# A change to a kernel

A Trainium2 kernel in raw Bass. Each change is traced through the code before it is run; then its result is given, and at the end why.

## The inputs

From the reference program:

~~~python
D_MODEL = 1024
BATCH = 1
SEQ = 512
DEPTH = 1
N_MEM = 256
GDN_HEADS = 8
GDN_DK = 128
GDN_DV = 128
GDN_KW = GDN_HEADS * GDN_DK
GDN_VW = GDN_HEADS * GDN_DV
SHORT_CONV = 4
CHUNK = 64
CONV_CH = D_MODEL
CONV_WIDTH = 31
XATTN_HEADS = 4
XATTN_HD = D_MODEL // XATTN_HEADS
D_FF = 2816
QKV_W = 2 * GDN_KW + GDN_VW
IN_SIZES = (QKV_W, GDN_VW, GDN_HEADS, GDN_HEADS, 2 * CONV_CH, 2 * D_MODEL)
IN_WIDTH = QKV_W + GDN_VW + 2 * GDN_HEADS + 2 * CONV_CH + 2 * D_MODEL
DN_ALPHA = (2 * DEPTH) ** 0.25
DN_BETA = (8 * DEPTH) ** -0.25
LN_EPS = 1e-5
RMS_EPS = 1e-6
_first_inputs = first_inputs
_narrow_inputs = first_inputs
D_MIX = 2 * D_MODEL
SSD_WIDTH = D_MIX // 2
SSD_HEAD_DIM = 64
SSD_HEADS = SSD_WIDTH // SSD_HEAD_DIM
SSD_GROUPS = 2
SSD_HPG = SSD_HEADS // SSD_GROUPS
SSD_STATE = 128
SSD_CONV = 5
SSD_CHUNK = 64
XBC_WIDTH = SSD_WIDTH + 2 * SSD_GROUPS * SSD_STATE
HG_WIDTH = D_MIX - SSD_WIDTH
HG_EXPAND = 128
HG_HEADS = HG_WIDTH // HG_EXPAND
HG_DK = HG_EXPAND
def setup_inputs(seed=0):
    out = dict(first_inputs(seed))
    for name, value in second_inputs(seed + 1).items():
        if name != "x":
            out[name + "_2"] = value
    for name, value in third_inputs(seed + 2).items():
        if name != "x":
            out[name + "_3"] = value
    return out
def setup_inputs(seed=0):
    import zlib
    import numpy as np
    out = dict(_drawn_inputs(seed))
    spreads = {}
    factors = {'d_skip_2': 62.518, 'e_sgu_ln_b_3': 2.696}
    for name, (base, spread) in spreads.items():
        noise = np.random.default_rng([zlib.crc32(name.encode()), seed]).standard_normal(out[name].shape)
        drawn = base * np.exp(spread * noise) if base else spread * noise
        out[name] = __import__('jax').numpy.asarray(drawn.astype(out[name].dtype))
    for name, factor in factors.items():
        out[name] = (out[name] * factor).astype(out[name].dtype)
    return out
~~~

## The kernel

This version passes the check below. Parts that the changes do not touch are left out, as marked.

~~~python
import math
from contextlib import ExitStack
from itertools import zip_longest
import concourse.bass as bass
from concourse import mybir
F32 = mybir.dt.float32
U32 = mybir.dt.uint32
ALU = mybir.AluOpType
ACT = mybir.ActivationFunctionType
AX = mybir.AxisListType.X
MUL, ADD, SUB, MAX, MIN = ALU.mult, ALU.add, ALU.subtract, ALU.max, ALU.min
TOK = 512
NT = 4
# ... lines 14 to 37 left out
        self.dry, self.at, self.count = True, {}, {}
# ... lines 39 to 44 left out
        self.at[step] = (sem, self.count[sem.name])
# ... lines 46 to 54 left out
        self.name, self.e, self.at, self.seen, self.latest = name, eng, at, {}, (None, 0)
# ... lines 56 to 65 left out
    def wait_ge(self, sem, value):
        if sem is not None and self.seen.get(sem.name, 0) < value:
            self.seen[sem.name] = value
            self.e.wait_ge(sem, value)
    def inc(self, sem, *step):
        self.at.add(sem, 1, step)
        self.latest = self.at.at[step]
        return sem
    def also(self, *step):
        self.at.at[step] = self.latest
    def fence(self, *step):
        self.at.at[("fence", self.name, *step)] = self.latest
class Turns:
# ... lines 79 to 81 left out
    def only(self, which):
        self.turn = tuple(which)
# ... lines 84 to 90 left out
        before = self.user.get(k)
# ... lines 92 to 99 left out
class Tiles:
    def __init__(self, aps):
        self.aps = aps
    def __call__(self, k):
        return self.aps[k]
class Gemm:
    def __init__(self, name, W, c0, nf, nk, X, ready, tok=False, among=None):
        self.among = among
        self.name, self.W, self.c0, self.nf, self.nk, self.X, self.ready = name, W, c0, nf, nk, X, ready
        self.tok = tok
# ... lines 110 to 115 left out
def run(steps):
    for _ in steps:
        pass
# ... lines 119 to 125 left out
def assemble(nc, ctx, io, out):
    at = Marks()
    def sb(name, shape):
        return ctx.enter_context(nc.sbuf_tensor(name, shape, F32))
    sem = {}
# ... lines 131 to 143 left out
    t512 = [t[:, 0:TOK] for t in T]
    small = sb("small", [128, 64])
    cols = 53215 - NCON * 128 - NPAR - NROW - 4 * 2048 - 8 * 516 - 64 - 64
    main = sb("main", [128, cols])[:, :]
    PS = [ctx.enter_context(nc.psum_tensor(f"ps{i}", [128, 512], F32))[:, :] for i in range(8)]
    banks, weights = Turns(8), Turns(4)
    def mem(at_, tiles, width=TOK):
        return View(main[:, at_:at_ + tiles * width].rearrange("p (a b) -> p a b", b=width))
# ... lines 152 to 156 left out
    def par(name, k=0):
        return params[:, PCOL[name] + k:PCOL[name] + k + 1]
# ... lines 159 to 165 left out
    def bank(*step):
        return PS[banks.of.get(step, 0)]
# ... lines 168 to 171 left out
    def pe_pair(pe, g, j):
        s, m, n = sem["pe", "dense"], min(2, g.nf - j), g.X(0).shape[1]
        into = [banks.take(g.name, j + f, among=g.among) for f in range(m)]
        for kg in range(0, g.nk, 8):
            kk = min(8, g.nk - kg)
            slot, _ = weights.take(g, j, kg)
            wv = wbuf[slot][:, 0:kk * m * 128].rearrange("p (t n) -> p t n", t=kk)
            pe.wait_ge(*at("w", g.name, j, kg))
            for f in range(m):
                b, before = into[f]
                if kg == 0 and before:
                    pe.wait_ge(*at("out", *before))
                for k in range(kk):
                    pe.wait_ge(*at(*g.ready, kg + k))
                    i = pe.mm(PS[b][:, 0:n], wv[:, k, f * 128:(f + 1) * 128], g.X(kg + k),
                              start=kg + k == 0, stop=kg + k == g.nk - 1)
                    if k % 4 == 3 and k < kk - 1:
                        yield
                if kg + kk == g.nk:
                    i.then_inc(pe.inc(s, "mm", g.name, j + f), 1)
                else:
                    i.then_inc(pe.inc(s, "mm part", g.name, j + f, kg), 1)
                if f == m - 1:
                    pe.also("w used", g.name, j, kg)
                yield
# ... lines 197 to 205 left out
    def pe_gemm(pe, g):
        for j in range(0, g.nf, 2):
            yield from pe_pair(pe, g, j)
    def out_gemm(g, out_of):
        for j in range(0, g.nf, 2):
            yield from out_pair(g, j, out_of)
    def pe_tok(pe, g, first, ncols):
        s = sem["pe", "dense"]
        for j in range(first, ncols, 256):
            m = min(256, ncols - j)
            slot, _ = weights.take(g, j, m)
            wv = wbuf[slot][:, 0:g.nk * m].rearrange("p (t n) -> p t n", t=g.nk)
            pe.wait_ge(*at("w", g.name, j, m))
            for t in range(g.X.ap.shape[2] // 128):
                b, before = banks.take(g.name, t, j, among=g.among)
                if before:
                    pe.wait_ge(*at("out", *before))
                for k in range(g.nk):
                    pe.wait_ge(*at(*g.ready, k))
                    i = pe.mm(PS[b][:, 0:m], g.X.ap[:, k, t * 128:(t + 1) * 128], wv[:, k, :], start=k == 0,
                              stop=k == g.nk - 1)
                i.then_inc(pe.inc(s, "mm", g.name, t, j), 1)
                if 128 * (t + 1) == g.X.ap.shape[2]:
                    pe.also("w used", g.name, j, m)
                yield
    def sp_weights(sp):
        for (g, j, kg), slot, before in weights.order:
# ... lines 233 to 246 left out
    def input_here(name):
        weights.order.append(((name, 0, 0), None, None))
    def pe_sum(pe, name, aps, ready, lhsT=None):
        b, before = banks.take(*name)
# ... lines 251 to 257 left out
        b, before = banks.take("squares", name)
# ... lines 259 to 285 left out
    def act_squares(a, name, X, ready, nt, total=False):
# ... lines 287 to 298 left out
    def pe_ln(pe, name, X=None, ready=None, between=lambda pe: None):
# ... lines 300 to 305 left out
    def act_ln(a, name, X, g, bias, func=ACT.Identity, between=lambda a: None, later=lambda a: None):
        s = sem["act", "norm"]
        a.wait_ge(*at("mm", "mean", name))
        a.act(t512[0], bank("mean", name), ACT.Copy, scale=1.0 / D).then_inc(a.inc(s, "out", "mean", name), 1)
        between(a)
        act_squares(a, name, X, ("centred", name), 8)
        later(a)
        act_root(a, name, t512[4])
        for k in range(8):
            a.wait_ge(*at("scaled", name, k))
            a.act(X(k), X(k), func, bias=par(bias, k), scale=par(g, k)).then_inc(a.inc(s, "ln", name, k), 1)
    def dve_ln(v, name, X, ready, eps, between=lambda v: None):
# ... lines 318 to 327 left out
    def act_rms(a, name, X, ready, nt=8, out=None, bias=None, scale=None, total=False, rstd=t512[4]):
# ... lines 329 to 335 left out
    def dve_rms(v, name, X, ready, out, scale=None, eps=1e-6, nt=8, rstd=t512[4]):
# ... lines 337 to 361 left out
        b, before = banks.take("head", name, i)
# ... lines 363 to 379 left out
        a.act(tmp, tmp, ACT.Exp, scale=-1.0).then_inc(a.inc(s, "exp", name), 1)
        a.wait_ge(*at("exp", name))
        a.act(tmp, tmp, ACT.Ln, bias=1.0).then_inc(a.inc(s, "log", name), 1)
    X = mem(0, 8)
# ... lines 384 to 389 left out
    def pe_ffn(pe, name, n, ready, aside=()):
# ... lines 391 to 405 left out
    def dve_ffn(v, name, ready, total, aside=iter(())):
# ... lines 407 to 427 left out
    def pe_inverse(pe, s, name, x, MT, Dm, DT, fwd, n=4):
# ... lines 429 to 441 left out
        for m in LEVELS[1:]:
# ... lines 443 to 448 left out
            t.then_inc(pe.inc(s, "mm", "inv x", m, *name), 1)
# ... lines 450 to 455 left out
            pe.wait_ge(*at("out", "inv x", m, *name))
            if m > 2:
                pe.wait_ge(*at("out", "inv t", m, *name))
            if m < 64:
                for i in range(n):
                    t = pe.mm(one(PS[b], i), one(DT, i), one(x, i), start=True, stop=True)
                t.then_inc(pe.inc(s, "mm", "inv y", m, *name), 1)
                have = ("out", "inv y", m, *name)
                yield
            else:
# ... lines 466 to 468 left out
                t.then_inc(pe.inc(s, "mm", "inv y", m, *name), 1)
        yield
    def act_inverse(a, s, name, Dm, DT, n=4):
        yield
        a.wait_ge(*at("mm", "inv d", 1, *name))
        a.copy(Dm[:, 0:n * 128], bank("inv d", 1, *name)[:, 0:n * 128]).then_inc(
            a.inc(s, "out", "inv d", 1, *name), 1)
        yield
        for m in LEVELS[1:]:
            if m > 2:
                a.wait_ge(*at("mm", "inv t", m, *name))
                a.copy(DT[:, 0:n * 128], bank("inv t", m, *name)[:, 0:n * 128]).then_inc(
# ... lines 481 to 485 left out
    def start_inverse(v, s, name, MT, DT, fwd, n=4):
        v.tt(c3(DT), c3(MT), mid(const(("a" if fwd else "b") + "1"), n), MUL).then_inc(v.inc(s, "inv first", *name), 1)
        v.wait_ge(*at("inv first", *name))
        v.tt(c3(DT), mid(ident, n), c3(DT), SUB).then_inc(v.inc(s, "inv start", *name), 1)
    def dve_inverse(v, s, name, x, Dm, DT, fwd, n=4):
# ... lines 491 to 494 left out
        for m in LEVELS[1:]:
            mask = halves(const(("b" if fwd else "a") + str(m)), m, h)
            k = 64 // m
            own = lambda a: a[:, 0:w].rearrange("p (n g c b) -> p n g c b", n=n, c=2, b=m)[:, :, :, h, :]
            b = bank("inv x", m, *name)
            v.wait_ge(*at("mm", "inv x", m, *name))
# ... lines 501 to 504 left out
            t.then_inc(v.inc(s, "out", "inv x", m, *name), 1)
            yield
            b = bank("inv y", m, *name)
            v.wait_ge(*at("mm", "inv y", m, *name))
            if m < 64:
                o = halves(Dm[:, 0:w], m, h)
                v.wait_ge(*at("out", "inv d" if m == 2 else "inv y", m // 2, *name))
                v.tt(o, o, halves(b[:, 0:w], m, h), SUB).then_inc(v.inc(s, "out", "inv y", m, *name), 1)
                yield
            else:
                r = slice(64 * h, 64 * h + 64)
                o = halves(DT[r, 0:w], m, 1 - h)
                v.wait_ge(*at("out", "inv t", m, *name))
# ... lines 518 to 523 left out
    Yc, Q = mem(25840, 8), mem(4096, 24)
    pad4 = [mem(29936 + 516 * i, 1, 516)(0) for i in range(4)]
    GC = YC = mem(32000, 8)
# ... lines 527 to 535 left out
    G_gc = [Gemm(f"gc{f}", w_in, 7184 + 256 * f, 2, 8, X, x1) for f in range(4)]
# ... lines 537 to 547 left out
    def act_mod(a):
        a.act(cact, params[:, PCOL["c_2"]:PCOL["c_2"] + 8], ACT.Silu).then_inc(a.inc(sem["act", "mod"], "c act"), 1)
    def dve_mod_rows(v):
        for m in range(24):
# ... lines 552 to 554 left out
            if k:
                v.wait_ge(*at("mod", m - 3))
                t = v.stt(acc, MW[m % 7], cact[:, k:k + 1], acc, MUL, ADD)
# ... lines 558 to 562 left out
        b, before = banks.take("mod")
# ... lines 564 to 569 left out
    def dve_mod(v):
# ... lines 571 to 575 left out
        for o, k, n in ((48, 8, "norm_mix_w_2"), (56, 32, "norm_mlp_w_2")):
            v.stt(md[:, o:o + 8], md[:, k:k + 8], 1.0, params[:, PCOL[n]:PCOL[n] + 8], ADD, MUL).then_inc(
                v.inc(s, "mod scale", o), 1)
    def pe_mixers(pe):
        for j in range(0, 8, 2):
            run(pe_pair(pe, G_gate, j))
            run(pe_pair(pe, G_lin, j))
        b, before = banks.take("head sums", "qk", among=(0,))
        banks.only(range(1, 8))
        if before:
# ... lines 586 to 602 stand in the diff
        b, before = banks.take("head sums", "o1")
        if before:
            pe.wait_ge(*at("out", *before))
        for i in range(8):
            pe_head_sums(pe, "o1", b, i, t512[i], ("o square", i))
        for j in range(0, 8, 2):
            run(pe_pair(pe, G_z, j))
            for i in (j, j + 1):
                pe_head_spread(pe, "o1", i)
        run(pe_gemm(pe, G_ga))
        run(pe_gemm(pe, G_gout))
        run(pe_gemm(pe, G_mix))
        pe.fence("mix")
    def act_mixers(a):
        s = sem["act", "conv"]
        after(a, "ln1")
        for f in range(8):
# ... lines 620 to 622 left out
            a.act(G2(f % 2), bank("glu gate", f), ACT.Sigmoid).then_inc(a.inc(s, "out", "glu gate", f), 1)
        for f in range(8):
            for i in range(3):
# ... lines 626 to 631 left out
                a.copy(src[:, 3:515], bank(f"qkv{f}", i)).then_inc(a.inc(s, "out", f"qkv{f}", i), 1)
                a.wait_ge(*at("conv4", q))
                a.act(Q(q), t512[q % 4], ACT.Silu).then_inc(a.inc(s, "q", q), 1)
                if q < 16:
                    if q > 3:
# ... lines 637 to 653 stand in the diff
        a.wait_ge(*at("out", "ab", 3, 0))
        a.act(be, ab[:, :, 8:16], ACT.Sigmoid).then_inc(a.inc(s, "beta"), 1)
        act_gdn(a)
# ... lines 657 to 663 left out
        for f in range(8):
            a.wait_ge(*at("mm", "z", f))
            a.act(Z1(f), bank("z", f), ACT.Silu).then_inc(a.inc(s, "out", "z", f), 1)
        for f in range(8):
            a.wait_ge(*at("mm", "ga", f))
            a.act(GA(f), bank("ga", f), ACT.Sigmoid).then_inc(a.inc(s, "out", "ga", f), 1)
        a.fence("mix")
    def dve_mixers(v):
        s = sem["dve", "conv"]
# ... lines 673 to 676 left out
        def conv31(f):
            v.wait_ge(*at("out", "glu lin", f))
            v.wait_ge(*at("cp pad"))
            dve_conv(v, s, ("conv31", f), Yc(f), Cp(f), 31, lambda j: par("conv_dw_w", 8 * j + f),
                     bias=par("conv_dw_b", f))
        for f in range(8):
# ... lines 683 to 685 left out
            if f % 2:
                conv31(f // 2)
        for f in range(8):
            for i in range(3):
                q = 3 * f + i
                if q > 3:
# ... lines 692 to 699 stand in the diff
            v.wait_ge(*at("mm", "head", "qk", i))
            v.stt(Q(i), Q(i), 128 ** -0.5 if i < 8 else 1.0, bank("head", "qk", i), MUL, MUL).then_inc(
                v.inc(s, "out", "head", "qk", i), 1)
            v.also("q normed", i)
        def between(v):
# ... lines 705 to 709 left out
        dve_ln(v, "conv ln", Yc, ("conv31",), 1e-5, between)
# ... lines 711 to 713 left out
        v.stt(gl, gl, 0.0, ab_tmp, MAX, ADD).then_inc(v.inc(s, "gdn dt"), 1)
        v.wait_ge(*at("gdn dt"))
        v.wait_ge(*at("gdn a"))
        v.stt(gl, gl, -1.0, mid(g_al, 4), MUL, MUL).then_inc(v.inc(s, "gdn g"), 1)
# ... lines 718 to 721 left out
        for h in range(8):
            v.wait_ge(*at("mm", "head", "o1", h))
            v.stt(O1(h), O1(h), par("gdn_norm_g"), bank("head", "o1", h), MUL, MUL).then_inc(
# ... lines 725 to 758 left out
        b, before = banks.take("gdn e", c)
# ... lines 760 to 811 left out
    def dve_gdn_prepare(v, c):
# ... lines 813 to 825 left out
        v.stt(sm[:, 16:24], sm[:, 0:8], -1.0, be[:, c, :], MUL, MUL).then_inc(v.inc(s, "gdn nb", c), 1)
# ... lines 827 to 859 left out
    def pe_gdn_steps(pe, c):
# ... lines 861 to 863 left out
        for half in range(2):
# ... lines 865 to 881 left out
            pe.wait_ge(*at("out", "inv y", 64, "gdn", c, 0))
            pe.wait_ge(*at("out", "inv y", 64, "gdn", c, 1))
# ... lines 884 to 909 left out
    def act_gdn_steps(a, c):
        s = sem["act", "gdn"]
        ts_ = slice(c * 128, (c + 1) * 128)
        for half in range(2):
# ... lines 914 to 917 left out
            a.copy(vn_at.ap[:, hs, :], c3(bank("gdn vn", c, half))).then_inc(a.inc(s, "out", "gdn vn", c, half), 1)
            yield
            a.wait_ge(*at("mm", "gdn o", c, half))
            a.copy(O1.ap[:, hs, ts_], c3(bank("gdn o", c, half))).then_inc(a.inc(s, "out", "gdn o", c, half), 1)
# ... lines 922 to 925 left out
    def dve_gdn_steps(v, c):
# ... lines 927 to 929 left out
        for half in range(2):
# ... lines 931 to 942 left out
            if c < NT - 1:
                b = bank("gdn ds", c, half)
                v.wait_ge(*at("mm", "gdn ds", c, half))
                for i in range(4):
                    h = 4 * half + i
                    o = b[:, i * 128:(i + 1) * 128]
                    if c:
                        v.wait_ge(*at("gdn s", c - 1, h))
                        t = v.stt(S1(h), S1(h), EB.ap[:, h, 127:128], o, MUL, ADD)
# ... lines 952 to 963 left out
    def pe_gdn(pe):
        banks.only(range(2, 8))
        mixed(pe_gdn_prepare(pe, 0), pe_gemm(pe, G_cout), 2)
        banks.only(range(8))
        pe.fence("gdn first")
        gdn_rounds(pe, pe_gdn_prepare, pe_gdn_steps)
        input_here("after gdn")
    def act_gdn(a):
        mixed(act_gdn_prepare(a, 0), out_gemm(G_cout, None), 2)
        a.fence("gdn first")
        gdn_rounds(a, act_gdn_prepare, act_gdn_steps)
    def dve_gdn(v):
        def out(f, b):
            v.wait_ge(*at("out", f"gc{f // 2}", f % 2))
            v.wait_ge(*at("mm", "conv out", f))
            v.stt(YC(f), b, par("b_conv_out", f), GC(f), ADD, MUL).then_inc(
                v.inc(sem["dve", "conv"], "out", "conv out", f), 1)
        mixed(dve_gdn_prepare(v, 0), out_gemm(G_cout, out), 2)
        v.fence("gdn first")
        gdn_rounds(v, dve_gdn_prepare, dve_gdn_steps)
    M = mem(25840, 8, 256)
    KT, VM, QT = mem(6144, 8, 256), mem(8192, 2, 1024), mem(10240, 8)
    O2, PT, E = mem(14336, 8), mem(18432, 8), mem(22528, 4, 1024)
    xsm = mem(26624, 1, 64)
    XSC = 256 ** -0.5
    G_xk = Gemm("xk", io["w_xkv"], 0, 8, 8, M, ("memory",))
    G_xv = Gemm("xv", io["w_xkv"], 1024, 0, 8, M, ("memory",), tok=True)
    G_xq = Gemm("xq", io["w_xq"], 0, 8, 8, X, ("ln", "ln2"))
    G_xo = Gemm("xo", io["w_xo"], 0, 8, 8, O2, ("out", "xo in"))
    def pe_xattn_first(pe):
        input_here("mem")
        for j in (0, 2):
            run(pe_pair(pe, G_xk, j))
    def act_xattn_keys(a, fs):
        after(a, "mix")
        for f in fs:
            a.wait_ge(*at("mm", "xk", f))
            a.copy(KT(f), bank("xk", f)[:, 0:256]).then_inc(a.inc(sem["act", "xattn"], "out", "xk", f), 1)
    def pe_xattn(pe):
# ... lines 1003 to 1009 stand in the diff
                b, before = banks.take("scores", t, g)
                if before:
                    pe.wait_ge(*at("out", *before))
                for i in range(2):
                    h = 2 * g + i
                    for k in range(2):
                        pe.wait_ge(*at("out", "xq", 2 * h + k))
                        pe.wait_ge(*at("out", "xk", 2 * h + k))
# ... lines 1018 to 1023 stand in the diff
                pe.wait_ge(*at("out", *before))
            for t in range(NT):
# ... lines 1026 to 1028 left out
        for t in range(2):
            for j in range(0, 1024, 256):
                pe.wait_ge(*at("out", "xv", t, j))
        for f in range(8):
# ... lines 1033 to 1036 left out
            for k in range(2):
                pe.wait_ge(*at("out", "probs", 2 * h + k))
                m = pe.mm(PS[b], VM.ap[:, k, f * 128:(f + 1) * 128], PT(2 * h + k), start=k == 0, stop=k == 1)
            m.then_inc(pe.inc(s, "mm", "xo in", f), 1)
        run(pe_gemm(pe, G_xo))
        pe.fence("xattn")
# ... lines 1043 to 1052 stand in the diff
        for t in range(NT):
            mx, ssum = xsm.ap[:, 0, t * 8:t * 8 + 4], xsm.ap[:, 0, t * 8 + 4:t * 8 + 8]
            a.wait_ge(*at("score max", t))
            for h in range(4):
                a.act(E.ap[:, t, h * 256:(h + 1) * 256], bank("scores", t, h // 2)[:, (h % 2) * 256:(h % 2) * 256 + 256],
                      ACT.Exp, bias=mx[:, h:h + 1], scale=XSC, accum_out=ssum[:, h:h + 1]).then_inc(
# ... lines 1059 to 1064 stand in the diff
        for f in range(8):
            a.wait_ge(*at("mm", "xo in", f))
            a.copy(O2(f), bank("xo in", f)).then_inc(a.inc(s, "out", "xo in", f), 1)
        a.fence("xattn")
    def dve_xattn(v):
# ... lines 1070 to 1084 left out
        dve_residual(v, "xo", ("ln", "ln2"), "ln3")
# ... lines 1086 to 1088 left out
    h2 = ("rms", "b2 in")
    Y2 = mem(8448, 16)
    U2 = [mem(8448 + 8192 * half, 16) for half in range(2)]
    G_out2 = [Gemm(f"out2 {k}", io["w_out_2"][1024 * k:1024 * k + 1024, :], 0, 8, 8, View(Y2.ap[:, 8 * k:8 * k + 8, :]),
# ... lines 1093 to 1124 left out
    def dve_block2(v):
# ... lines 1126 to 1138 left out
        for i in range(2):
# ... lines 1140 to 1143 left out
            for f in range(8):
                v.wait_ge(*at("out", "out2 1" if i == 0 else "down0", f))
                v.wait_ge(*at("mm", f"down{i}", f))
                v.stt(X(f), bank(f"down{i}", f), mcol(40 + f), X(f), MUL, ADD).then_inc(
# ... lines 1148 to 1176 left out
    def act_hv(a, j):
        for t in range(NT):
            a.wait_ge(*at("mm", "hv", t, j))
            a.copy(HV[j // 512].ap[:, t, j % 512:j % 512 + 256], bank("hv", t, j)[:, 0:256]).then_inc(
                a.inc(sem["act", "ssd"], "out", "hv", t, j), 1)
            yield
    def act_ssd_fill(a):
        def out(f, b):
            a.wait_ge(*at("mm", "hq", f))
            a.copy(HQ(f), b).then_inc(a.inc(sem["act", "ssd"], "out", "hq", f), 1)
# ... lines 1187 to 1473 left out
        def out(f, b):
            hs = slice(512 * (f % 2), 512 * (f % 2) + 512)
            o = 8 * d + f
            K, F = HK[g][:, hs], HE[0][:, hs]
            a.wait_ge(*at("mm", G_hf[d].name, f))
            if i > 1:
                a.wait_ge(*at("mm", "hg kt", i - 2))
            a.act(K, b, ACT.Sigmoid, scale=-1.0).then_inc(a.inc(s, "hg sigmoid k", i, f), 1)
            if i:
                a.wait_ge(*at("hg e", i - 1, 1))
                a.wait_ge(*at("hg k", i - 1, 1))
            a.act(F, b, ACT.Sigmoid).then_inc(a.inc(s, "out", G_hf[d].name, f), 1)
            a.wait_ge(*at("hg bounds"))
            a.wait_ge(*at("hg sigmoid k", i, f))
            a.act(K, K, ACT.Copy, scale=hcol(32, o)).then_inc(a.inc(s, "hg k0", i, f % 2), 1)
            a.wait_ge(*at("out", G_hf[d].name, f))
            a.act(F, F, ACT.Identity, bias=hcol(16, o), scale=hcol(32, o)).then_inc(a.inc(s, "hg f", i, f % 2), 1)
# ... lines 1491 to 1501 left out
        b, before = banks.take("hg level", i, n)
# ... lines 1503 to 1509 left out
    def pe_hg_levels(pe, i):
        s, h, d, g = sem["pe", "hgrn"], 2 * (i % 4), i // 4, i % 2
        K, Q = HK[g], HQE[g]
# ... lines 1513 to 1524 left out
        b, before = banks.take("hg level", i, 6)
# ... lines 1526 to 1535 left out
        for b, before in two:
# ... lines 1537 to 1546 left out
    def dve_hg_levels(v, i):
        s, d, g = sem["dve", "hgrn"], i // 4, i % 2
        K, Q = HK[g], HQE[g]
# ... lines 1550 to 1579 left out
    def act_hg_levels(a, i):
# ... lines 1581 to 1586 left out
        for k in range(2):
            ps, fs = slice(64 * k + 32 * d, 64 * k + 32 * d + 32), slice(32 - 32 * d, 64 - 32 * d)
# ... lines 1589 to 1641 left out
        b, before = banks.take("hg sums", i)
# ... lines 1643 to 1734 left out
    def act_hgrn(a):
# ... lines 1736 to 1742 left out
        for f in range(8):
# ... lines 1744 to 1746 left out
            a.act(t512[f], bank("hg gate", f), ACT.Silu).then_inc(a.inc(s, "out", "hg gate", f), 1)
# ... lines 1748 to 1764 left out
    def dve_hgrn(v):
# ... lines 1766 to 1781 left out
        for h in range(8):
            v.wait_ge(*at("mm", "hg rstd all", h))
            v.stt(Y2(8 + h), Y2(8 + h), par("hg_norm_w_2"), bank("hg rstd all", h), MUL, MUL).then_inc(
# ... lines 1785 to 1789 left out
    H3 = mem(4096, 8)
# ... lines 1791 to 1797 left out
    def pe_even(pe):
# ... lines 1799 to 1806 left out
        for f in range(8):
# ... lines 1808 to 1810 left out
            pe.wait_ge(*at("ln", "sgu", f))
# ... lines 1812 to 1817 left out
            pe.wait_ge(*at("sgu weights"))
# ... lines 1819 to 1825 left out
    def act_even(a):
        s = sem["act", "even"]
        act_rms(a, "even", X, x3)
        for f in range(8):
            a.wait_ge(*at("mm", "even v", f))
            a.copy(V3(f), bank("even v", f)).then_inc(a.inc(s, "out", "even v", f), 1)
        act_ln(a, "sgu", V3, "e_sgu_ln_g_3", "e_sgu_ln_b_3")
        for j in range(0, 8, 2):
            for f in (j, j + 1):
# ... lines 1835 to 1838 left out
                a.copy(pad3[j // 2 % 2].ap[:, f % 2, 1:513], bank("even x", f)).then_inc(
                    a.inc(s, "out", "even x", f), 1)
            for f in (j, j + 1):
# ... lines 1842 to 1844 left out
                a.act(U3(f % 2), bank("even z", f), ACT.Silu).then_inc(a.inc(s, "out", "even z", f), 1)
        for f in range(8):
            a.wait_ge(*at("mm", "sgu tp", f))
            a.copy(t512[f], bank("sgu tp", f)).then_inc(a.inc(s, "out", "sgu tp", f), 1)
        for f in range(8):
            a.wait_ge(*at("y3", 6 + f if f < 2 else 8 + f - 2))
            a.wait_ge(*at("mm", "even s", f))
            a.act(U3(f % 2), bank("even s", f), ACT.Silu).then_inc(a.inc(s, "out", "even s", f), 1)
    def dve_even(v):
# ... lines 1854 to 1861 left out
        for j in range(0, 8, 2):
            src = pad3[j // 2 % 2]
            for f in (j, j + 1):
# ... lines 1865 to 1869 left out
                dve_conv(v, s, ("conv3", f), Y3(f), src(f % 2), 3, lambda i: par("e_conv_w_3", 8 * i + f))
# ... lines 1871 to 1890 left out
        for f in range(8):
# ... lines 1892 to 1894 left out
            if f:
                dve_total_squares(v, "odd", f - 1)
        dve_total_squares(v, "odd", 7)
    o_in = io["o_w_in_3"]
# ... lines 1899 to 1910 stand in the diff
        s = sem["pe", "odd"]
        pe_total_squares(pe, "odd")
# ... lines 1913 to 1921 stand in the diff
                    pe.wait_ge(*at("out", *before))
                pe.wait_ge(*at("out", "f", g))
# ... lines 1924 to 1929 stand in the diff
            for k in range(2):
                for c in range(NT):
                    pe.wait_ge(*at("out", "dft d", g, c))
# ... lines 1933 to 1945 stand in the diff
        s = sem["act", "odd"]
        act_rms(a, "odd", X, x4, total=True, rstd=t512[7])
        for f in range(25):
            a.wait_ge(*at("mm", "p", f))
# ... lines 1950 to 1976 stand in the diff
        dve_rms(v, "odd", X, x4, H3, scale=lambda k: par("o_norm_g_3", k), rstd=t512[7])
        v.fill(PP.ap[:, :, 0:1], 0.0).then_inc(v.inc(s, "pp left"), 1)
        v.fill(PP.ap[:, :, 513:514], 0.0).then_inc(v.inc(s, "pp pad"), 1)
# ... lines 1980 to 1996 stand in the diff
        for f in range(8):
            v.wait_ge(*at("out", "odd out", f))
            v.wait_ge(*at("mm", "odd out f", f))
            v.tt(X(f), X(f), bank("odd out f", f), ADD).then_inc(v.inc(s, "out", "odd out f", f), 1)
# ... lines 2001 to 2003 left out
        dve_rms(v, "final", X, ("out", "odd out f"), X, scale=lambda k: par("final_norm_g_3", k))
# ... lines 2005 to 2008 left out
    FMs = [Tiles([mem(21042 + 1024 * i, 2)(k) for k in range(2)] + [wv[1](2), wv[1](3)]) for i in range(3)]
# ... lines 2010 to 2012 left out
    MSs = [[Tiles([wv[3](2 * (i % 2) + hd), wv[2](2 * hd), wv[2](2 * hd + 1), MS3[i % 3][hd]]) for hd in range(2)]
# ... lines 2014 to 2034 left out
        b, before = banks.take(*name)
# ... lines 2036 to 2042 left out
        b, before = banks.take(*name)
# ... lines 2044 to 2053 left out
        a.wait_ge(*at("rw mix"))
        a.act(out, PP.ap[:, f, 1:513], ACT.Copy, scale=om(25 * d + f)).then_inc(a.inc(s, "mixed half", *step), 1)
    def dve_shifted(v, s, step, out, f, d):
# ... lines 2057 to 2068 stand in the diff
    def pe_rw_products(pe, i):
        s, ft, d = sem["pe", "rwkv"], i // 2, i % 2
        FM, VK, MS = FMs[i % 3], VKs[i % 3], MSs[i % 6]
        cs = slice(ft * 128, (ft + 1) * 128)
        two = [banks.take(name, i) for name in ("rw w", "rw a")]
        for b, before in two:
# ... lines 2075 to 2135 left out
    def act_rw_products(a, i):
# ... lines 2137 to 2143 left out
        a.act(t_sg, bank("rw w", i), ACT.Sigmoid, bias=par("o_w0_3", 8 * d + ft)).then_inc(
            a.inc(s, "out", "rw w", i), 1)
        a.wait_ge(*at("mm", "rw a", i))
        a.act(t_al, bank("rw a", i), ACT.Sigmoid, bias=par("o_a0_3", 8 * d + ft)).then_inc(
# ... lines 2148 to 2157 left out
        a.act(u3(s3), tot, ACT.Exp, scale=-C0).then_inc(a.inc(s, "rw s3", i), 1)
        yield
        a.wait_ge(*at("rw pc", i))
        a.act(t_ep, t_pc, ACT.Exp, scale=-C0).then_inc(a.inc(s, "rw ep", i), 1)
        a.act(t_en, t_pc, ACT.Exp, scale=C0).then_inc(a.inc(s, "rw en", i), 1)
# ... lines 2163 to 2168 left out
        a.act(t_kk, t_k, ACT.Square, scale=par("o_k_k_3", ft)).then_inc(a.inc(s, "rw kk square", i), 1)
# ... lines 2170 to 2185 left out
        for k in range(3):
            a.wait_ge(*at("mm", "rw tp", i, k))
            a.copy(VK(k), bank("rw tp", i, k)).then_inc(a.inc(s, "out", "rw tp", i, k), 1)
# ... lines 2189 to 2191 left out
        a.wait_ge(*at("mm", "rw rhs own", i))
        a.copy(RPs[i % 3], bank("rw rhs own", i)).then_inc(a.inc(s, "out", "rw rhs own", i), 1)
        yield
        if d == 0:
            a.wait_ge(*at("mm", "rw y own", i))
            if ft:
                a.wait_ge(*at("rw r", i - 1))
            a.copy(Y4(ft), bank("rw y own", i)).then_inc(a.inc(s, "out", "rw y own", i), 1)
        yield
    def dve_rw_products(v, i):
# ... lines 2202 to 2289 left out
    def pool_rwkv(p):
        s = sem["pool", "rwkv"]
        after(p, "p")
        for i in range(16):
            MS = MSs[i % 6]
            for hd in range(2):
                for kind in range(4):
                    if kind == 0 and i > 1:
                        p.wait_ge(*at("mm", "inv y", 64, "rw", i - 2, hd))
                    if kind in (1, 2) and i:
                        p.wait_ge(*at("mm", "rw y own", i - 1))
# ... lines 2301 to 2308 left out
    def pe_rw_inverse(pe, i):
        yield from zip(*[pe_inverse(pe, sem["pe", "rwkv"], ("rw", i, hd), r_x[hd], MSs[i % 6][hd](0), DM(hd),
                                    DTs[i % 3](hd), i % 2 == 0) for hd in range(2)])
    def act_rw_inverse(a, i):
        if i:
            for hd in range(2):
                a.wait_ge(*at("out", "inv y", 64, "rw", i - 1, hd))
        yield from zip(*[act_inverse(a, sem["act", "rwkv"], ("rw", i, hd), DM(hd), DTs[i % 3](hd)) for hd in range(2)])
    def dve_rw_inverse(v, i):
        yield from zip(*[dve_inverse(v, sem["dve", "rwkv"], ("rw", i, hd), r_x[hd], DM(hd), DTs[i % 3](hd), i % 2 == 0)
                         for hd in range(2)])
    def pe_rw_chain(pe, i):
# ... lines 2321 to 2325 left out
        for n, c in enumerate(ssd_order(d)):
# ... lines 2327 to 2340 left out
            pe.wait_ge(*(at("out", "rw rhs", i, n) if n else at("out", "rw rhs own", i)))
            for hd in range(2):
                pe.wait_ge(*at("out", "inv y", 64, "rw", i, hd))
# ... lines 2344 to 2372 left out
    def act_rw_chain(a, i):
# ... lines 2374 to 2386 left out
    def dve_rw_chain(v, i):
# ... lines 2388 to 2392 left out
        for n, c in enumerate(ssd_order(d)):
            if n:
                v.wait_ge(*at("mm", "rw rhs", i, n))
                v.wait_ge(*at("out", "rw rhs own", i))
# ... lines 2397 to 2404 left out
            if n < NT - 1:
# ... lines 2406 to 2416 left out
                v.stt(RS_S1((n + 1) % 2), RS_S, s1[:, ahead:ahead + 1], block, MUL, MUL).then_inc(
# ... lines 2418 to 2421 left out
        v.wait_ge(*at("out", "rw y own", 2 * ft + 1))
# ... lines 2423 to 2429 left out
        v.stt(y, bank("rw mean", ft), -1.0 / 64, y, MUL, ADD).then_inc(v.inc(s, "out", "rw mean", ft), 1)
# ... lines 2431 to 2437 left out
        v.stt(y, y, par("o_lnx_g_3", ft), bank("rw rstd all", ft), MUL, MUL).then_inc(
            v.inc(s, "out", "rw rstd all", ft), 1)
# ... lines 2440 to 2450 stand in the diff
        after(a, "p")
        for d in range(2):
# ... lines 2453 to 2459 stand in the diff
        mu = params[:, PCOL["o_mu_3"]:PCOL["o_mu_3"] + 50]
        v.ts(OM[:, 0:50], mu, -1.0, 1.0, MUL, ADD).then_inc(v.inc(s, "rw mix mu"), 1)
        v.ts(OM[:, 50:58], params[:, PCOL["o_k_a_3"]:PCOL["o_k_a_3"] + 8], -1.0, 1.0, MUL, ADD).then_inc(
            v.inc(s, "rw mix"), 1)
# ... lines 2464 to 2470 stand in the diff
            k, j = m // 3, 2048 * (m % 3)
            if m > 6:
                sp.wait_ge(*at("mod", m - 7))
            sp.e.dma_start(MW[m % 7], io["ada_w_2"][128 * k:128 * k + 128, j:j + 2048]).then_inc(
                at.add(mod_landed[m % 7], 16, ("mod rows", m)), 16)
        if name == "mem":
            after(sp, "gdn")
            sp.e.dma_start(M.ap, io["memT"].rearrange("(t p) n -> p t n", p=128)).then_inc(
# ... lines 2479 to 2481 left out
        if name == "after gdn":
            after(sp, "gdn")
        if name == "sgu":
            after(sp, "b2")
            sp.e.dma_start(GB.ap.rearrange("p a b -> p (a b)"),
                           io["sgub"].partition_broadcast(128).rearrange("p a n -> p (a n)")).then_inc(
                at.add(inputs["sgub"], 16, ("sgu bias",)), 16)
            sp.e.dma_start(GW.ap, io["sguw"]).then_inc(at.add(inputs["sguw"], 16, ("sgu weights",)), 16)
        if name == "lora":
# ... lines 2491 to 2498 stand in the diff
            sp.e.dma_start(FW.ap, io["fnet"]).then_inc(at.add(inputs["dft"], 16, ("dft",)), 16)
    def sync_program(eng):
        sp = Engine("sp", eng, at)
        sp.e.dma_start(params[:, :], io["params"]).then_inc(tables, 16)
        sp.e.dma_start(rows[:, :], io["rows"].partition_broadcast(128).rearrange("p a n -> p (a n)")).then_inc(tables, 16)
        sp.e.dma_start(consts[:, :], io["consts"]).then_inc(tables, 16)
        sp.e.dma_start(X.ap, io["xT"].rearrange("(t p) n -> p t n", p=128)).then_inc(
# ... lines 2506 to 2508 left out
        sp_weights(sp)
        for k in range(8):
            sp.wait_ge(*at("rms", "final", k))
            sp.e.dma_start(out[128 * k:128 * k + 128, :], X(k)).then_inc(at.add(inputs["y"], 16, ("y", k)), 16)
        sp.wait_ge(*at("y", 7))
    def tensor_program(eng):
# ... lines 2515 to 2517 left out
        pe_ln(pe, "ln1", between=pe_mod)
        pe.fence("ln1")
        pe_mixers(pe)
        pe_ln(pe, "ln2", between=pe_xattn_first)
        pe_xattn(pe)
        pe_ln(pe, "ln3")
        pe_ffn(pe, "ffn2", 2, ("ln", "ln3"))
# ... lines 2525 to 2615 left out
def kernel(**inputs):
# ... lines 2617 to 2621 left out
    io = {k[3:]: nc.dram_tensor(k, v.shape, mybir.dt.from_np(v.dtype), kind="ExternalInput").ap()
# ... lines 2623 to 2627 left out
~~~

## The check

Each version is built for the chip and then run in the instruction-level simulator with its race detector on. The run must end, and the outputs must be finite and agree with the reference within bounds. A version can fail by a data race, a semaphore race, a deadlock, NaN or inf, wrong values, a read of memory that it has not written, or a refusal by the build. The simulator fills memory that was never written with NaN and refuses most reads of bytes that still belong to an earlier tile.

## Change 1, to the kernel above

~~~diff
--- before.py
+++ after.py
@@ -586,17 +586,19 @@
             pe.wait_ge(*at("out", *before))
         for f in range(8):
             run(pe_gemm(pe, G_qkv[f]))
-            if f % 2:
-                run(pe_gemm(pe, G_gc[f // 2]))
             if f > 1:
                 for q in range(3 * f - 6, min(16, 3 * f - 3)):
                     pe_head_sums(pe, "qk", b, q, t512[4 + q % 4], ("qk square", q))
         banks.only(range(8))
+        for i in range(2):
+            run(pe_gemm(pe, G_gc[i]))
         def between(pe):
             run(pe_tok(pe, G_ab, 0, 16))
             for i in range(8):
                 pe_head_spread(pe, "qk", i)
+            run(pe_gemm(pe, G_gc[2]))
         pe_ln(pe, "conv ln", Yc, ("conv31",), between)
+        run(pe_gemm(pe, G_gc[3]))
         for i in range(8, 16):
             pe_head_spread(pe, "qk", i)
         pe_gdn(pe)
@@ -637,17 +639,22 @@
                         a.wait_ge(*at("mm", "head sums", "qk", q - 4))
                     a.wait_ge(*at("q", q))
                     a.act(t512[4 + q % 4], Q(q), ACT.Square).then_inc(a.inc(s, "qk square", q), 1)
-            if f % 2:
-                for i in range(2):
-                    a.wait_ge(*at("mm", f"gc{f // 2}", i))
-                    a.act(GC(f - 1 + i), bank(f"gc{f // 2}", i), ACT.Sigmoid).then_inc(
-                        a.inc(s, "out", f"gc{f // 2}", i), 1)
+        def gates(a, f):
+            a.wait_ge(*at("mm", f"gc{f // 2}", f % 2))
+            a.act(GC(f), bank(f"gc{f // 2}", f % 2), ACT.Sigmoid).then_inc(a.inc(s, "out", f"gc{f // 2}", f % 2), 1)
+        for f in range(4):
+            gates(a, f)
         act_head_root(a, "qk", 64)
         def between(a):
             for t in range(NT):
                 a.wait_ge(*at("mm", "ab", t, 0))
                 a.copy(ab[:, t, :], bank("ab", t, 0)[:, 0:16]).then_inc(a.inc(s, "out", "ab", t, 0), 1)
-        act_ln(a, "conv ln", Yc, "conv_ln_g", "conv_ln_b", ACT.Silu, between)
+        def later(a):
+            for f in (4, 5):
+                gates(a, f)
+        act_ln(a, "conv ln", Yc, "conv_ln_g", "conv_ln_b", ACT.Silu, between, later)
+        for f in (6, 7):
+            gates(a, f)
         a.wait_ge(*at("dt in"))
         act_softplus(a, s, "gdn dt", gl, ab_tmp)
         a.act(g_al, prow("gdn_a_log"), ACT.Exp).then_inc(a.inc(s, "gdn a"), 1)
@@ -692,8 +699,8 @@
                     v.wait_ge(*at("q", q - 4))
                 v.wait_ge(*at("out", f"qkv{f}", i))
                 dve_conv(v, s, ("conv4", q), t512[q % 4], pad4[q % 4], 4, lambda j: par("gdn_conv_qkv", 24 * j + q))
-            if f % 2:
-                conv31(4 + f // 2)
+            if f in (0, 2, 4, 5):
+                conv31((4, 0, 5, 0, 6, 7)[f])
         dve_head_root(v, "qk", 64, 15, 1.0, 1e-6)
         def scaled(i):
             v.wait_ge(*at("head rstd", "qk"))
@@ -1003,7 +1010,6 @@
         s = sem["pe", "xattn"]
         for j in (4, 6):
             run(pe_pair(pe, G_xk, j))
-        run(pe_tok(pe, G_xv, 0, 1024))
         run(pe_gemm(pe, G_xq))
         for t in range(NT):
             for g in range(2):
@@ -1018,6 +1024,7 @@
                         m = pe.mm(PS[b][:, i * 256:(i + 1) * 256], QT.ap[:, 2 * h + k, t * 128:(t + 1) * 128],
                                   KT(2 * h + k), start=k == 0, stop=k == 1)
                 m.then_inc(pe.inc(s, "mm", "scores", t, g), 1)
+        run(pe_tok(pe, G_xv, 0, 1024))
         for f in range(8):
             b, before = banks.take("probs", f)
             if before:
@@ -1043,10 +1050,6 @@
     def act_xattn(a):
         s = sem["act", "xattn"]
         act_xattn_keys(a, range(4, 8))
-        for j in range(0, 1024, 256):
-            for t in range(2):
-                a.wait_ge(*at("mm", "xv", t, j))
-                a.copy(VM.ap[:, t, j:j + 256], bank("xv", t, j)[:, 0:256]).then_inc(a.inc(s, "out", "xv", t, j), 1)
         for f in range(8):
             a.wait_ge(*at("mm", "xq", f))
             a.copy(QT(f), bank("xq", f)).then_inc(a.inc(s, "out", "xq", f), 1)
@@ -1059,6 +1062,10 @@
                     a.inc(s, "exp", "scores", t, h), 1)
                 if h % 2:
                     a.also("out", "scores", t, h // 2)
+        for j in range(0, 1024, 256):
+            for t in range(2):
+                a.wait_ge(*at("mm", "xv", t, j))
+                a.copy(VM.ap[:, t, j:j + 256], bank("xv", t, j)[:, 0:256]).then_inc(a.inc(s, "out", "xv", t, j), 1)
         for f in range(8):
             a.wait_ge(*at("mm", "probs", f))
             a.copy(PT(f), bank("probs", f)).then_inc(a.inc(s, "out", "probs", f), 1)
@@ -1899,12 +1906,13 @@
     x4 = ("out", "even out")
     PP = mem(8192, 25, 514)
     Y4 = Tiles([PP.ap[:, 24 if k == 0 else k - 1, 0:TOK] for k in range(8)])
-    F4, U4, YF = mem(21042, 4), mem(23090, 4, 256), mem(24114, 4)
+    F4, U4, YF = mem(22066, 4), mem(21042, 4, 256), mem(24114, 4)
+    H3b = Tiles([mem(4096 + 512 * k if k < 6 else 32306 + 512 * (k - 6), 1)(0) for k in range(8)])
     DD, DS, FW = mem(26162, 1, 256), mem(26418, 8), mem(30514, 4, 128)
     G_p = Gemm("p", o_in, 0, 25, 8, H3, ("rms", "odd"))
-    G_f = Gemm("f", o_in, 4224, 4, 8, H3, ("rms", "odd 2"))
-    G_zc = Gemm("zc", o_in, 3200, 8, 8, H3, ("rms", "odd 2"))
-    G_zf = Gemm("zf", o_in, 4736, 4, 8, H3, ("rms", "odd 2"))
+    G_f = Gemm("f", o_in, 4224, 4, 8, H3b, ("rms", "odd 2"))
+    G_zc = Gemm("zc", o_in, 3200, 8, 8, H3b, ("rms", "odd 2"))
+    G_zf = Gemm("zf", o_in, 4736, 4, 8, H3b, ("rms", "odd 2"))
     G_oc = Gemm("odd out", io["o_w_out_3"], 0, 8, 8, Y4, ("y4",))
     G_of = Gemm("odd out f", io["o_w_out_3"][1024:1536, :], 0, 8, 4, YF, ("yf",))
     def pe_odd(pe):
@@ -1913,9 +1921,7 @@
         run(pe_gemm(pe, G_p))
         pe.fence("p")
         pe_rwkv(pe)
-        run(pe_gemm(pe, G_f))
-        run(pe_gemm(pe, G_zc))
-        for g in range(4):
+        def dft_d(g):
             for c in range(NT):
                 b, before = banks.take("dft d", g, c)
                 if before:
@@ -1924,6 +1930,7 @@
                 pe.wait_ge(*at("dft"))
                 pe.mm(PS[b][:, 0:256], F4.ap[:, g, c * 128:(c + 1) * 128], DD(0), start=True, stop=True).then_inc(
                     pe.inc(s, "mm", "dft d", g, c), 1)
+        def dft_s(g):
             b, before = banks.take("dft s", g)
             if before:
                 pe.wait_ge(*at("out", *before))
@@ -1933,13 +1940,35 @@
                     t = pe.mm(PS[b], U4.ap[:, c, k * 128:(k + 1) * 128], DS(4 * k + c), start=k + c == 0,
                               stop=k + c == 4)
             t.then_inc(pe.inc(s, "mm", "dft s", g), 1)
+        def fnet(g):
             b, before = banks.take("fnet", g)
             if before:
                 pe.wait_ge(*at("out", *before))
             pe.wait_ge(*at("out", "dft s", g))
             pe.mm(PS[b], FW(g), t512[g], start=True, stop=True).then_inc(pe.inc(s, "mm", "fnet", g), 1)
-        run(pe_gemm(pe, G_zf))
-        run(pe_gemm(pe, G_oc))
+        run(pe_pair(pe, G_zc, 0))
+        input_here("dft")
+        dft_d(0)
+        run(pe_pair(pe, G_zc, 2))
+        dft_s(0)
+        run(pe_pair(pe, G_zc, 4))
+        fnet(0)
+        dft_d(1)
+        run(pe_pair(pe, G_zc, 6))
+        dft_s(1)
+        run(pe_pair(pe, G_zf, 0))
+        fnet(1)
+        dft_d(2)
+        run(pe_pair(pe, G_zf, 2))
+        dft_s(2)
+        run(pe_pair(pe, G_oc, 0))
+        fnet(2)
+        dft_d(3)
+        run(pe_pair(pe, G_oc, 2))
+        dft_s(3)
+        run(pe_pair(pe, G_oc, 4))
+        fnet(3)
+        run(pe_pair(pe, G_oc, 6))
         run(pe_gemm(pe, G_of))
         pe_total_squares(pe, "final")
     def act_odd(a):
@@ -1950,27 +1979,46 @@
             a.copy(PP.ap[:, f, 1:513], bank("p", f)).then_inc(a.inc(s, "out", "p", f), 1)
         a.fence("p")
         act_rwkv(a)
-        for f in range(4):
-            a.wait_ge(*at("mm", "f", f))
-            a.copy(F4(f), bank("f", f)).then_inc(a.inc(s, "out", "f", f), 1)
-        for f in range(8):
-            a.wait_ge(*at("mm", "zc", f))
-            a.act(t512[f], bank("zc", f), ACT.Silu).then_inc(a.inc(s, "out", "zc", f), 1)
-        for g in range(4):
+        def zc(*fs):
+            for f in fs:
+                a.wait_ge(*at("mm", "zc", f))
+                a.act(t512[f], bank("zc", f), ACT.Silu).then_inc(a.inc(s, "out", "zc", f), 1)
+        def zf(*fs):
+            for f in fs:
+                a.wait_ge(*at("y4", 4 + f))
+                a.wait_ge(*at("mm", "zf", f))
+                a.act(t512[4 + f], bank("zf", f), ACT.Silu).then_inc(a.inc(s, "out", "zf", f), 1)
+        def dft_d(g):
             for c in range(NT):
                 if g:
                     a.wait_ge(*at("mm", "dft s", g - 1))
                 a.wait_ge(*at("mm", "dft d", g, c))
                 a.copy(U4(c), bank("dft d", g, c)[:, 0:256]).then_inc(a.inc(s, "out", "dft d", g, c), 1)
+        def dft_s(g):
             a.wait_ge(*at("y4", g))
             a.wait_ge(*at("mm", "dft s", g))
             a.copy(t512[g], bank("dft s", g)).then_inc(a.inc(s, "out", "dft s", g), 1)
+        def fnet(g):
             a.wait_ge(*at("mm", "fnet", g))
             a.copy(YF(g), bank("fnet", g)).then_inc(a.inc(s, "out", "fnet", g), 1)
-        for f in range(4):
-            a.wait_ge(*at("y4", 4 + f))
-            a.wait_ge(*at("mm", "zf", f))
-            a.act(t512[4 + f], bank("zf", f), ACT.Silu).then_inc(a.inc(s, "out", "zf", f), 1)
+        zc(0, 1)
+        dft_d(0)
+        zc(2, 3)
+        dft_s(0)
+        zc(4, 5)
+        fnet(0)
+        dft_d(1)
+        zc(6, 7)
+        dft_s(1)
+        zf(0, 1)
+        fnet(1)
+        dft_d(2)
+        zf(2, 3)
+        dft_s(2)
+        fnet(2)
+        dft_d(3)
+        dft_s(3)
+        fnet(3)
         act_rms(a, "final", X, ("out", "odd out f"), total=True)
     def dve_odd(v):
         s = sem["dve", "odd"]
@@ -1980,17 +2028,18 @@
         v.fence("p")
         dve_rwkv(v)
         after(v, "rwkv")
-        for k in range(8):
-            v.stt(H3(k), X(k), par("o_norm_g_3", k), t512[7], MUL, MUL).then_inc(
-                v.inc(sem["dve", "norm"], "rms", "odd 2", k), 1)
         for f in range(8):
             v.wait_ge(*at("out", "zc", f))
             v.tt(Y4(f), Y4(f), t512[f], MUL).then_inc(v.inc(s, "y4", f), 1)
-        for f in range(4):
+        def yf(f):
             v.wait_ge(*at("out", "fnet", f))
             v.wait_ge(*at("out", "zf", f))
             v.tt(YF(f), YF(f), t512[4 + f], MUL).then_inc(v.inc(s, "yf", f), 1)
-        for f in range(8):
+        for f in range(3):
+            yf(f)
+        for f in range(8):
+            if f == 4:
+                yf(3)
             v.wait_ge(*at(*x4, f))
             v.wait_ge(*at("mm", "odd out", f))
             v.tt(X(f), X(f), bank("odd out", f), ADD).then_inc(v.inc(s, "out", "odd out", f), 1)
@@ -2057,12 +2106,12 @@
         o = 0 if d == 0 else 2
         v.wait_ge(*at("mixed half", *step))
         v.stt(out, PP.ap[:, f, o:o + 512], par("o_mu_3", 25 * d + f), out, MUL, ADD).then_inc(v.inc(s, *step), 1)
-    def rw_rounds(e, products, inverse, chain):
+    def rw_rounds(e, products, inverse, chain, aside):
         none = iter(())
         run(products(e, 0))
         for r in range(-1, 16):
             streams = [chain(e, r) if r >= 0 else none, inverse(e, r + 1) if r < 15 else none]
-            streams += [products(e, r + 2) if r < 14 else none] * 2
+            streams += [products(e, r + 2) if r < 14 else aside(e, r)] * 2
             while [g for g in streams if next(g, "end") != "end"]:
                 pass
         e.fence("rwkv")
@@ -2440,11 +2489,34 @@
         v.wait_ge(*at("out", "rw rstd all", ft))
         v.wait_ge(*at("rw bonus", ft))
         v.stt(y, y, par("o_lnx_b_3", ft), bon, ADD, ADD).then_inc(v.inc(s, "rw out", ft), 1)
+    def pe_rw_aside(pe, r):
+        if r == 14:
+            return
+        for slot in (2, 3):
+            input_here(f"rw slot {slot}")
+            weights.only((slot,))
+            yield from pe_pair(pe, G_f, 2 * slot - 4)
+    def act_rw_aside(a, r):
+        if r == 14:
+            return
+        def out(f, b):
+            a.wait_ge(*at("mm", "f", f))
+            a.copy(F4(f), b).then_inc(a.inc(sem["act", "odd"], "out", "f", f), 1)
+        yield from out_gemm(G_f, out)
+    def dve_rw_aside(v, r):
+        if r == 14:
+            v.wait_ge(*at("mm", "rw a", 15))
+            v.wait_ge(*at("mm", "rw u", 13, NT - 1))
+            for k in range(8):
+                v.stt(H3b(k), X(k), par("o_norm_g_3", k), t512[7], MUL, MUL).then_inc(
+                    v.inc(sem["dve", "norm"], "rms", "odd 2", k), 1)
+                yield
     def pe_rwkv(pe):
         input_here("lora")
         banks.only(range(1, 8))
-        rw_rounds(pe, pe_rw_products, pe_rw_inverse, pe_rw_chain)
+        rw_rounds(pe, pe_rw_products, pe_rw_inverse, pe_rw_chain, pe_rw_aside)
         banks.only(range(8))
+        weights.only(range(4))
         input_here("after rwkv")
     def act_rwkv(a):
         s = sem["act", "rwkv"]
@@ -2453,7 +2525,7 @@
             act_shifted(a, s, ("rw lora in", d), TW(d), 24, d)
             a.wait_ge(*at("rw lora in", d))
             a.act(TW.ap[0:64, d, :], TW.ap[0:64, d, :], ACT.Tanh).then_inc(a.inc(s, "rw tanh", d), 1)
-        rw_rounds(a, act_rw_products, act_rw_inverse, act_rw_chain)
+        rw_rounds(a, act_rw_products, act_rw_inverse, act_rw_chain, act_rw_aside)
     def dve_rwkv(v):
         s = sem["dve", "rwkv"]
         after(v, "p")
@@ -2464,7 +2536,7 @@
         v.fill(Pc[:, :, 0:1], 0.0).then_inc(v.inc(s, "rw pc pad"), 1)
         for d in range(2):
             dve_shifted(v, s, ("rw lora in", d), TW(d), 24, d)
-        rw_rounds(v, dve_rw_products, dve_rw_inverse, dve_rw_chain)
+        rw_rounds(v, dve_rw_products, dve_rw_inverse, dve_rw_chain, dve_rw_aside)
     def sp_input(sp, name):
         if name.startswith("mod "):
             m = int(name[4:])
@@ -2491,8 +2563,13 @@
             after(sp, "p")
             sp.e.dma_start(LW.ap, io["lora"].rearrange("d l c -> l d c")).then_inc(
                 at.add(inputs["lora"], 16, ("lora",)), 16)
+        if name == "rw slot 2":
+            sp.wait_ge(*at("mm", "rw y own", 15))
+        if name == "rw slot 3":
+            sp.wait_ge(*at("mm", "inv y", 64, "rw", 15, 1))
         if name == "after rwkv":
             after(sp, "rwkv")
+        if name == "dft":
             sp.e.dma_start(DD(0), io["dft_d"]).then_inc(at.add(inputs["dft"], 16, ("dft", 0)), 16)
             sp.e.dma_start(DS.ap, io["dft_s"].rearrange("a (t p) n -> p (a t) n", p=128)).then_inc(
                 at.add(inputs["dft"], 16, ("dft", 1)), 16)
~~~

### Trace

1. The diff, in order.
   - `pe_mixers`: `G_gc` leaves the qkv loop. Gemms 0 and 1 follow `banks.only(range(8))`, 2 goes into `between`, 3 after `pe_ln`.
   - `act_mixers`: `gates` writes `GC(f)`. 0-3 come before `act_head_root`, 4-5 in `later`, 6-7 after `act_ln`.
   - `dve_mixers`: `conv31(4..7)` moves to f = 0, 2, 4, 5.
   - `pe_xattn` and `act_xattn`: `pe_tok(pe, G_xv, 0, 1024)` and its `VM` copies move behind the scores and the exps.
   - Odd block: `F4` and `U4` move, `H3b` is new, `G_f`, `G_zc` and `G_zf` read it, and the DFT is interleaved with the gemms.
   - `dve_odd`: `yf` is split, and the second norm leaves for the aside.
   - `rw_rounds` gains `aside`; three asides, two weight slots (2, 3) and `input_here` names "rw slot 2", "rw slot 3" and "dft" are added.

2. Gates and bank 0. Before the moved gemms, bank 0 holds ("head sums", "qk"). Could `G_gc[0]` wait on that bank while ACT waits on `mm gc0` ahead of `act_head_root`? PE would wait at `pe.wait_ge(*at("out", *before))`. The root's body is left out on both engines. The scale and eps, `1.0, 1e-6`, go to `dve_head_root`, which points to DVE draining the sums; on DVE nothing printed before that call waits on a gate. No cycle is shown; the deciding line is unseen.

3. Gates 4-7. PE order is mean, ab (4 takes), heads 0-7, gc2, then the squares if `between` stands after the mean as on ACT. ACT order is mean, ab copies, squares, gates 4 and 5, root. The gc2 gemm needs banks last used by heads, which DVE drains with `v.inc(s, "out", "head", "qk", i)`. No printed wait there depends on `later`. For gc3, ACT waits in `act_ln` on `scaled`, from DVE, and only then on `mm gc3`. The reader in `dve_gdn` keeps `v.wait_ge(*at("out", f"gc{f // 2}", f % 2))`, and the new increments carry exactly those names. X is not rewritten between. This closes.

4. conv31 indices. `(4, 0, 5, 0, 6, 7)[f]` gives f=0→4, f=2→5, f=4→6, f=5→7. Each tile runs once, after `glu lin` of the same f was produced in the earlier loop. `Yc` is at 25840..29936 and `Q` at 4096..16384, so they are disjoint. Closed.

5. The xv move: which memory does the gemm read, and who writes it now before the read? `G_xv` has X = M with `M = mem(25840, 8, 256)`. That is 8 × 256 = 2048 columns, 25840..27888. The neighbours are `E = mem(22528, 4, 1024)`, ending at 22528 + 4096 = 26624, and `xsm = mem(26624, 1, 64)`, 26624..26688. The latter lies inside M: 26624 − 25840 = 784 = 3 × 256 + 16, so xsm covers M tile 3, columns 16..79, on all partitions.

6. Old order. PE ran xk, xv, xq, scores. The softmax statistics come after `mm scores`, hence after every read of M on the in-order PE stream. The overlay was legal for that reason alone.

7. New order on PE: xk, xq, scores (t, g) for t = 0..3, then `pe_tok(pe, G_xv, 0, 1024)`. On ACT, `a.wait_ge(*at("score max", t))` is followed by exps whose `accum_out=ssum[:, h:h + 1]` writes xsm columns t·8+4..t·8+7. For t=0 these are 26628..26631, or M tile 3 columns 20..23; for t=3, 26652..26655, or columns 44..47. The `mx` columns t·8..t·8+3 are the statistics that `score max` announces; the producer's body is left out.

8. Run the first xv trip: j=0, t=0. It reads `g.X.ap[:, k, 0:128]` for k = 0..7, and at k=3 that is 26608..26736, which contains all of xsm. Its waits are the weights, the `out` mark of the bank's previous user, and `*g.ready`, which is "memory", long met. Is there a wait that puts all exps after this read, or all before it?

9. Count the banks. The xq gemm takes 8, the scores take 8, the xv gemm takes 8. If turns go round all 8, xv (0,0) gets the bank of scores (0,0) and waits for that mark, `a.also("out", "scores", t, h // 2)` at t=0, h=1. It waits for no exp at t=1, 2 or 3. `Turns.take` is partly left out, but in any rotation the first tile waits for one score bank's mark only.

10. Other direction. Does an exp at t=3 wait for an xv matmul? ACT waits on `score max` 3, which follows the `mm scores` marks of t=3. Those were issued before xv, and the ACT `xv` waits now come after the exps. So ACT's `ssum` write at t=3 and PE's read of M(3) have no ordering semaphore either way. The Trainium skill's architecture overview says the engines run in parallel and synchronise only through semaphores, so nothing else orders them.

11. Even if timing separated them, t=0's exps of heads 0 and 1 have finished before xv (0,0) begins, by its bank wait. M tile 3 columns 20..21 then hold exponent sums instead of the memory input, so VM is wrong for those memory tokens. Wrong values would therefore follow as well; the unordered overlap is met during execution, ahead of any output comparison.

12. VM itself: `VM = mem(8192, 2, 1024)`, 8192..10240, lies between KT and QT and collides with neither. `PE` waits `out xv` before the xo products, and the ACT copies still carry those marks. Fine.

13. Odd block, briefly. `U4` is 21042..22066, the first `FMs` tile, and `F4` is 22066..24114, tiles 1 and 2. ACT writes F4 only after `mm f`, in the round of chain 15, whose own tile is 15 % 3 = 0; tiles 1 and 2 belong to i = 13 and 14, whose chains PE issued in earlier rounds. `H3b` tiles are written behind `mm rw u 13` and `mm rw a 15`; what else lives in those columns is partly left out. In the tail, DVE's `yf(3)` waits `out fnet 3`, ACT's mark on its copy of the fnet 3 product, whose matmul PE issues after the oc pair at 4, and DVE stalls at f=4 only; no cycle appears with 8 banks.

14. Weighing. The xv move puts reads of M beside writes of xsm, which overlays M tile 3. It is present on every schedule, it comes earlier in the program than any doubt in the odd block, and no printed wait orders it. The race detector should report it first; corrupted values stand second. The possible bank-0 cycle of step 2 is earlier in time but has no printed support.

Verdict before the run: it fails with a data race (chance of passing: 4 in 100).

### Result

The version failed with a data race.

~~~text
RaceCondition: Single-core race (core 0)
READ(main) without proper synchronization with prior op WRITE(main) which is Activation instruction #303, but this READ is only synchronized with Activation instructions through #302.
Prior Instruction I-14504 : ACT Activation out=[dt.float32@main_set+23040:[[37179, 128], [1, 256]], dt.float32@main_set+26630:[[37179, 128], [1, 1]]] in=[dt.float32@ps6_set:[[512, 128], [1, 256]], dt.float32@main_set+26626:[[37179, 128], [1, 1]], 0.0625, 0] func=ActivationFunctionType.Exp  update:S[act_xattn]++1
Current Instruction I-3177 :  PE Matmult out=[dt.float32@ps5_set:[[512, 128], [1, 256]]] in=[dt.float32@w3_set+768:[[2048, 128], [1, 256]], dt.float32@main_set+26608:[[37179, 128], [1, 128]]] start_tensor_calc=False stop_tensor_calc=False tile_size=(128, 128) tile_position=(0, 0) 
~~~

## Trying a fix

Steps 5 to 10 found this: the ACT write at `main` column 26630 is `ssum` of t=0, h=2, inside the PE read of M tile 3, 26608..26735. `E` ends at 26624, past M's start at 25840, so its t=3 exps need moving too.

~~~diff
--- before.py
+++ after.py
@@ -991,6 +991,6 @@
     M = mem(25840, 8, 256)
     KT, VM, QT = mem(6144, 8, 256), mem(8192, 2, 1024), mem(10240, 8)
-    O2, PT, E = mem(14336, 8), mem(18432, 8), mem(22528, 4, 1024)
-    xsm = mem(26624, 1, 64)
+    O2, PT, E = mem(14336, 8), mem(18432, 8), mem(27888, 4, 1024)
+    xsm = mem(31984, 1, 64)
     XSC = 256 ** -0.5
     G_xk = Gemm("xk", io["w_xkv"], 0, 8, 8, M, ("memory",))
~~~

`E` becomes 27888..31984 and `xsm` 31984..32048, behind M's end at 27888 and within the 37179 columns, so the late xv reads meet no exp write. The space held the tail of `Yc`, `pad4` and the start of `YC`, likely all dead behind `after(a, "mix")`. A left-out buffer may still live there, and the odd block's overlays, reached only later, could show a second fault. Chance of passing: 72 in 100.

The patched version passed the check.

The run confirms that, with `E` and `xsm` starting where M ends, the late xv reads are free of the race, and that the outputs agree; the patched version was not run on a chip. It cures the fault: every reordering stays, no wait is added, and only the sharing of M's columns by `E` and `xsm` is given up. The forecast's "likely all dead" rested on left-out lines. The two moved lines were not tested alone.

## Why change 1 failed

The rule is the code's own overlay: columns inside an operand may be reused only behind their last read. Before the change, `run(pe_tok(pe, G_xv, 0, 1024))` preceded the scores, so PE had read M before any score existed. That order made legal both the statistics in `xsm` and the t=3 exponentials in `E`, an overlap that step 5 passes over. A chip would be harmed: values already written there would enter VM (not run).

The trace in hindsight. Steps 5 to 10 decided it, and the message bears out the single score-bank wait of step 9, which had to assume a rotation because part of `Turns.take` is left out. Step 5 is incomplete: it gives the ends of `E` and M but names only `xsm` as lying in M, though `E` covers M's first 784 columns. Step 10 relied on the unseen `score max` producer. Step 2 rested on the left-out root body, and step 13 left some `H3b` columns open; the patched version leaves both parts as the change made them and passes, so in the simulator those doubts end without a failure. Step 11's wrong values were not reached, as the race stopped the run; with the overlay gone their cause is gone too.

To carry over. When a gemm is moved behind later work, recompute the address range of its operand and look for all buffers overlaid on it that were legal only because the gemm had already read it. Then check that every write to the overlay waits for that read. Making the read wait for all the writes would end the race but leave the operand overwritten, so the overlay itself has to go or the read has to stay first.
